# A change to a kernel

A Trainium2 kernel in Tile. Each change is traced through the code before it is run; then its result is given, and at the end why.

## The inputs

From the reference program:

~~~python
D_MODEL = 1024
BATCH = 1
SEQ = 256
DEPTH = 2
GRID_W = 64
CTX_LEN = 256
EPS = 1e-6
ROPE_BASE = 10000.0
Q_BLOCK = 128
F32 = jnp.float32
ML_HEADS = 4
ML_DH = 64
ML_W = ML_HEADS * ML_DH
ML_CHUNK = 128
ML_COLS = 4 * ML_W + 4 * ML_HEADS
MLA_HEADS = 4
MLA_Q_RANK = 192
MLA_KV_RANK = 128
MLA_NOPE = 64
MLA_ROPE = 32
MLA_V = 64
MLA_W = MLA_HEADS * MLA_V
MLA_COLS = MLA_Q_RANK + MLA_KV_RANK + MLA_ROPE
SW_HEADS = 4
SW_KV_HEADS = 2
SW_DH = 64
SW_WINDOW = 128
SW_BLOCK = 128
SW_W = SW_HEADS * SW_DH
SW_COLS = (SW_HEADS + 2 * SW_KV_HEADS) * SW_DH
LRU_W = 256
LRU_BLOCKS = 4
LRU_BW = LRU_W // LRU_BLOCKS
LRU_CONV = 4
LRU_C = 8.0
LRU_COLS = 2 * LRU_W
D_IN = ML_COLS + MLA_COLS + SW_COLS + LRU_COLS
D_MIX = ML_W + MLA_W + SW_W + LRU_W
COL_SPLITS = (ML_COLS, ML_COLS + MLA_COLS, ML_COLS + MLA_COLS + SW_COLS)
D_FF = 2816
N_EXPERTS = 8
TOP_K = 2
D_FF_EXPERT = 3584
kernel_name = 'hybrid_mlstm_mla_swa_rglru_moe_dit'
~~~

The reference program's inputs, by name, type and shape:

~~~text
x: float32 [1, 256, 1024]
c: float32 [1, 1024]
ctx: float32 [1, 256, 1024]
c_ctx: float32 [1024]
ada_w: float32 [2, 1024, 6144]
ada_b: float32 [2, 6144]
norm_mix: float32 [2, 1024]
norm_ffn: float32 [2, 1024]
w_in: float32 [2, 1024, 2416]
w_out: float32 [2, 1024, 1024]
ml_gate_b: float32 [2, 16]
ml_out_norm: float32 [2, 256]
mla_q_norm: float32 [2, 192]
mla_w_uq: float32 [2, 192, 384]
mla_kv_norm: float32 [2, 128]
mla_w_ukv: float32 [2, 128, 512]
mla_q_gain: float32 [2, 96]
mla_k_gain: float32 [2, 96]
sw_q_gain: float32 [2, 64]
sw_k_gain: float32 [2, 64]
sw_sink: float32 [2, 4]
lru_conv_w: float32 [2, 4, 256]
lru_conv_b: float32 [2, 256]
lru_wa: float32 [2, 2, 4, 64, 64]
lru_ba: float32 [2, 2, 256]
lru_wx: float32 [2, 2, 4, 64, 64]
lru_bx: float32 [2, 2, 256]
lru_lam: float32 [2, 2, 256]
ffn_w13: float32 [1, 1024, 5632]
ffn_w2: float32 [1, 2816, 1024]
moe_router: float32 [1, 1024, 8]
moe_router_b: float32 [1, 8]
moe_w13: float32 [1, 8, 1024, 7168]
moe_w2: float32 [1, 8, 3584, 1024]
~~~

## The kernel

This version passes the check below. Parts that the changes do not touch are left out, as marked.

~~~python
from contextlib import ExitStack, contextmanager
from itertools import chain
import numpy as np
import concourse.bass as bass
import concourse.tile as tile
from concourse import mybir
F32 = mybir.dt.float32
F32R = mybir.dt.float32r
I32 = mybir.dt.int32
AF = mybir.ActivationFunctionType
OP = mybir.AluOpType
AX = mybir.AxisListType
PSUM = bass.MemoryType.PSUM
D = 1024
KD = 8
NT = 512
CT, LT = slice(0, 256), slice(256, 512)
SEGS = (CT, LT)
EPS = 1e-6
D_FF = 2816
FE = 3584
NE = 8
CONST_COLS = {
# ... lines 24 to 28 left out
OFF, SPAN = {}, {}
# ... lines 30 to 36 left out
NCONST = _o
def shape_constants():
    c = np.zeros((128, NCONST), np.float32)
    def put(name, a):
        _, _, o, w = OFF[name]
        c[:a.shape[0], o:o + w] = a
# ... lines 43 to 52 left out
    def rope(dim):
        nf = dim // 4
        fr = (np.float32(10000.0) ** (-np.arange(nf, dtype=np.float32) / np.float32(nf))).astype(np.float32)
        cs = np.ones((4, 128, dim), np.float32)
        sn = np.zeros((4, 128, dim), np.float32)
        for h, q in enumerate((rows, cols)):
            a = q.astype(np.float32)[:, None] * fr[None, :]
            co, si = np.cos(a), np.sin(a)
            o = h * dim // 2
            cs[2:, :, o:o + dim // 2] = np.concatenate([co, co], 1).reshape(2, 128, -1)
            sn[2:, :, o:o + dim // 2] = np.concatenate([-si, si], 1).reshape(2, 128, -1)
        return [x.transpose(1, 0, 2).reshape(128, -1) for x in (cs, sn)]
    for n, dim in (("mla", 32), ("swa", 64)):
        cs, sn = rope(dim)
# ... lines 67 to 77 left out
    put("iota", np.tile(np.arange(320), (128, 1)))
    put("idx8", np.tile(np.arange(8), (128, 1)))
    put("rev8", np.tile(8 - np.arange(8), (128, 1)))
    put("tri8", np.tile((np.arange(8)[None, :] < np.arange(8)[:, None]).reshape(1, 64), (128, 1)))
    return c
class Parts:
    def __init__(self, tiles, n):
        self.tiles, self.n = tiles, n
    def __getitem__(self, ix):
        _, k, *rest = ix
        return self.tiles[k // self.n][(slice(None), k % self.n, *rest)]
class Net:
    def __init__(self, tc, I, out, dbg=None, stage=99):
        self.tc, self.nc, self.I, self.out, self.dbg, self.stage = tc, tc.nc, I, out, dbg or {}, stage
        self.es = ExitStack()
        self.cp = self.es.enter_context(tc.tile_pool(name="const", bufs=1))
        self.cst = {}
        self.n = self.nsplit = self.pool_lo = 0
    @contextmanager
    def psum(self, name, **tags):
        with self.tc.tile_pool(name=name, bufs=1, space=PSUM) as self.ps:
            self.banks = tags
            yield
    def dump(self, name, ap, rows=None):
        if name in self.dbg:
            dst = self.dbg[name]
            self.nc.sync.dma_start(dst, ap)
    def C(self, name):
        g, o, _, w = OFF[name]
        return self.cst[g][:, o:o + w]
    def load_consts(self, group, mk):
        a, b = SPAN[group]
        self.cst[group] = mk("c_" + group, (128, b - a))
        self.nc.scalar.dma_start(self.cst[group], self.I["consts"][:, a:b])
    def bank(self, tag="A"):
        self.n += 1
        if tag not in self.banks:
            tag = next(iter(self.banks))
        return self.ps.tile([128, 512], F32, name=f"bank{tag}{self.n}", tag=tag, bufs=self.banks[tag])
    def load_w(self, shape, name, *parts):
        r = self.wp.tile(shape, F32, name=name, tag="raw", bufs=self.nraw)
        for d, src in parts:
            self.nc.sync.dma_start(d(r), src)
        return r
    def split_w(self, raw, shape, name):
        n = shape[1] // 2
        sh = [128, n, shape[2]]
        his, los = [], []
        with self.tc.high_priority(offset=self.ahead):
            for i in range(2):
                src = raw[:, i * n:(i + 1) * n]
                hi = self.wp.tile(sh, F32R, name=name + "h", tag="whi", bufs=self.nhl)
                lo = self.wp.tile(sh, F32R, name=name + "l", tag="wlo", bufs=self.nhl)
# ... lines 131 to 135 left out
                los.append(lo)
        return Parts(his, n), Parts(los, n)
    def raw(self, name, shape):
        return self.wp.tile(list(shape), F32, name=name, tag="raw", bufs=self.nraw)
    def weights(self, shape, name, src):
        with self.tc.high_priority(offset=self.ahead):
            r = self.load_w(shape, name, (lambda t: t, src))
        return self.split_w(r, shape, name)
    def setup(self):
        nc, cp, I = self.nc, self.cp, self.I
        self.load_consts("base", lambda n, s: cp.tile(list(s), F32, name=n))
# ... lines 147 to 149 left out
        nc.gpsimd.memset(p2, 1.0)
        rr = lambda a: a.rearrange("(r p) -> r p", p=128)
        q = nc.scalar
        q.dma_start(p2[0:8], I["c"].rearrange("o (r p) -> (o r) p", p=128))
        q.dma_start(p2[8:16], rr(I["c_ctx"]))
        for l in range(2):
# ... lines 156 to 158 left out
            q.dma_start(p1[o + 16:o + 64], rr(I["ada_b"][l]))
        f = lambda a: a.flatten_outer_dims()
        g = nc.gpsimd
        g.dma_start(p2[16:32], I["lru_conv_w"].rearrange("l j (c p) -> (l j c) p", p=128))
        g.dma_start(p2[32:36], I["lru_conv_b"].rearrange("l (c p) -> (l c) p", p=128))
        g.dma_start(p2[36:44], I["lru_ba"].rearrange("l d (c p) -> (l d c) p", p=128))
        g.dma_start(p2[44:52], I["lru_bx"].rearrange("l d (c p) -> (l d c) p", p=128))
        g.dma_start(p2[52:60], I["lru_lam"].rearrange("l d (c p) -> (l d c) p", p=128))
        g.dma_start(p2[60:64], I["ml_out_norm"].rearrange("l (c p) -> (l c) p", p=128))
        g.dma_start(p2[64:66], I["mla_kv_norm"])
        g.dma_start(p2[66:68], I["mla_q_norm"][:, 0:128])
        g.dma_start(p2[68:70, 0:64], I["mla_q_norm"][:, 128:192])
        g.dma_start(p2[70:72, 0:64], I["mla_q_gain"][:, 0:64])
        g.dma_start(p2[72:74, 0:64], I["mla_k_gain"][:, 0:64])
        g.dma_start(p2[74:76, 96:112], I["ml_gate_b"])
        self.pc1 = cp.tile([128, 128], F32, name="pc1")
        self.pc2 = cp.tile([128, 128], F32, name="pc2")
        for src, dst in ((p2, self.pc2), (p1, self.pc1)):
            b = self.bank()
            nc.tensor.transpose(b[:, 0:128], src, self.ident)
            nc.vector.tensor_copy(dst, b[:, 0:128])
        self.eps = cp.tile([128, 1], F32, name="eps")
        nc.vector.memset(self.eps, EPS)
        self.rowp = cp.tile([128, 2, 196], F32, name="rowp")
        o = 0
        for n, a, w in (("sw_q_gain", 0, 64), ("sw_k_gain", 0, 64), ("mla_q_gain", 64, 32), ("mla_k_gain", 64, 32),
                        ("sw_sink", 0, 4)):
            s = I[n][:, a:a + w]
            g.dma_start(self.rowp[:, :, o:o + w],
                        bass.AP(tensor=s.tensor, offset=s.offset, ap=[[0, 128], [s.shape[1] if a == 0 and w in (64, 4) else 96, 2], [1, w]]))
            o += w
        sl = cp.tile([128, 16], F32, name="sl")
        c16 = self.pc2[:, 0:16]
        nc.scalar.activation(sl, c16, AF.Exp, scale=-1.0)
        nc.vector.tensor_scalar(sl, sl, 1.0, None, op0=OP.add)
        nc.vector.reciprocal(sl, sl)
        nc.vector.tensor_tensor(sl, sl, c16, op=OP.mult)
        self.stat = cp.tile([128, 8, 4], F32R, name="stat")
        slv = sl.rearrange("p (s k) -> p k s", s=2)
        nc.scalar.activation(self.stat[:, :, 0:2], slv, AF.Copy)
        nc.vector.tensor_tensor(self.stat[:, :, 2:4], slv, self.stat[:, :, 0:2].bitcast(F32), op=OP.subtract)
        self.sl = sl
        self.mod = [cp.tile([128, 48, 2], F32, name=f"mod{l}") for l in range(2)]
        self.amod = {}
    def load_x(self):
        nc, cp = self.nc, self.cp
        self.xT = [cp.tile([128, NT], F32, name=f"xT{k}") for k in range(KD)]
        srcs = [self.I["ctx"], self.I["x"]]
        raws = []
        for s in range(2):
            raws.append(self.load_w([128, 2, D], f"xin{s}", (lambda t: t, srcs[s].rearrange("o (t p) d -> p (o t) d", p=128))))
        for k in range(KD):
            b = self.bank()
            for t in range(4):
                nc.tensor.transpose(b[:, t * 128:(t + 1) * 128], raws[t // 2][:, t % 2, k * 128:(k + 1) * 128], self.ident)
            if k % 2:
                nc.scalar.activation(self.xT[k], b, AF.Copy)
            else:
                nc.vector.tensor_copy(self.xT[k], b)
    def ada_src(self, l, n, u):
        return self.I["ada_w"][l, u * 512:(u + 1) * 512, n * 512:(n + 1) * 512].rearrange("(k p) c -> p k c", p=128)
    def ada_bias(self, l, n):
        o = l * 64 + 16 + 4 * n
        return self.pc1[:, o:o + 4].unsqueeze(2)
    def ada_chunk(self, l, n):
        nc = self.nc
        b = self.bank()
        for u in range(2):
            hi, lo = self.weights([128, 4, 512], "ada", self.ada_src(l, n, u))
            for k in range(4):
                for i, w in enumerate((hi, lo)):
                    nc.tensor.matmul(b[0:4], lhsT=self.stat[:, u * 4 + k, :], rhs=w[:, k, :],
                                     start=(u == 0 and k == 0 and i == 0), stop=(u == 1 and k == 3 and i == 1))
        row = self.wp.tile([4, 512], F32, name="adarow", tag="adat", bufs=1)
        nc.scalar.activation(row, b[0:4], AF.Copy)
        b2 = self.bank()
        for j in range(4):
            nc.tensor.matmul(b2[:, 2 * j:2 * j + 2], lhsT=row[:, j * 128:(j + 1) * 128],
                             rhs=self.C("sel4")[0:4], start=True, stop=True)
        nc.vector.tensor_tensor(self.mod[l][:, 4 * n:4 * n + 4, :], b2[:, 0:8].rearrange("p (j s) -> p j s", s=2),
                                self.ada_bias(l, n).to_broadcast([128, 4, 2]), op=OP.add)
    def ada_vec(self, l, n, mk, segs=(0, 1), pool_segs=()):
        nc = self.nc
        acc = mk("adaacc", (128, 2, 512))
        for u in range(2):
            r = mk("adav", (128, 4, 512))
            nc.sync.dma_start(r, self.ada_src(l, n, u))
            for k in range(4):
                for m in segs:
                    sc = self.sl[:, 8 * m + 4 * u + k:8 * m + 4 * u + k + 1]
                    a = acc[:, m]
                    first = u == 0 and k == 0
                    if m in pool_segs:
                        t = a
                        if not first:
                            t = mk("adat", (128, 512))
                        nc.gpsimd.tensor_scalar(t, r[:, k], sc, 1.0, op0=OP.mult, op1=OP.mult)
                        if not first:
                            nc.gpsimd.tensor_tensor(a, a, t, op=OP.add)
                    elif first:
                        nc.vector.tensor_scalar(a, r[:, k], sc, None, op0=OP.mult)
                    else:
                        nc.vector.scalar_tensor_tensor(a, r[:, k], sc, a, op0=OP.mult, op1=OP.add)
        m0, ns = segs[0], len(segs)
        with self.tc.high_priority():
            b = self.bank("C")
            for j in range(4):
                for m in segs:
                    nc.tensor.matmul(b[:, 2 * j + m:2 * j + m + 1], lhsT=acc[:, m, j * 128:(j + 1) * 128],
                                     rhs=self.C("ones")[:, 0:1], start=True, stop=True)
            nc.vector.tensor_tensor(self.mod[l][:, 4 * n:4 * n + 4, m0:m0 + ns],
                                    b[:, 0:8].rearrange("p (j s) -> p j s", s=2)[:, :, m0:m0 + ns],
                                    self.ada_bias(l, n).to_broadcast([128, 4, ns]), op=OP.add)
            if l == 1 and n >= 10:
                b = self.bank("C")
                nc.tensor.matmul(b, lhsT=self.C("ones"), rhs=acc[:, 0], start=True, stop=True)
                s = self.g2row[:, (n - 10) * 512:(n - 9) * 512]
                nc.vector.tensor_tensor(s, b, s, op=OP.add)
    def scale_mod(self, l, which, ns=2):
        a = self.cp.tile([128, 8, 2], F32, name=f"am{l}{which}")
        o = 8 + 24 * which
        g = self.pc1[:, l * 64 + 8 * which:l * 64 + 8 * which + 8].unsqueeze(2).to_broadcast([128, 8, ns])
        self.nc.vector.scalar_tensor_tensor(a[:, :, 0:ns], self.mod[l][:, o:o + 8, 0:ns], 1.0, g, op0=OP.add, op1=OP.mult)
        self.amod[l, which] = a
    def make_h(self, l, which, mk, segs=(0, 1)):
        nc = self.nc
        c0, c1 = (0 if 0 in segs else 256), 512
        w = c1 - c0
        t0 = c0 // 128
        acc = mk("sqa", F32)
        for k in range(KD):
            sq = acc if k == 0 else mk("sq", F32)
            nc.scalar.activation(sq[:, :w], self.xT[k][:, c0:c1], AF.Square)
            if k:
                (nc.gpsimd if k < KD - 1 else nc.vector).tensor_tensor(acc[:, :w], acc[:, :w], sq[:, :w], op=OP.add)
        b = self.bank()
        for t in range(w // 128):
            nc.tensor.matmul(b[:, t:t + 1], lhsT=acc[:, t * 128:(t + 1) * 128], rhs=self.C("ones")[:, 0:1], start=True, stop=True)
        rc = self.sm(f"rc{l}{which}", (128, 4))
        self.rstd(rc[:, t0:], b[:, 0:4 - t0], D)
        rs = self.bank()
        dg = mk("dgr", F32)
        for t in range(t0, 4):
            nc.vector.tensor_scalar(dg[:, t * 128:(t + 1) * 128], self.ident, rc[:, t:t + 1], None, op0=OP.mult)
        nc.tensor.matmul(rs[:, c0:], lhsT=self.C("ones"), rhs=dg[:, c0:], start=True, stop=True)
        a = self.amod[l, which]
        sh = 24 * which
        hh, hl = [], []
        for k in range(KD):
            h = mk(f"hh{k}", F32R)
            lo = mk(f"hl{k}", F32R)
            hA = mk("hA", F32)
            for s in segs:
                m = 1 - s
                c = SEGS[s]
                nc.vector.scalar_tensor_tensor(hA[:, c], self.xT[k][:, c], a[:, k, m:m + 1], rs[:, c], op0=OP.mult, op1=OP.mult)
                shc = self.mod[l][:, sh + k, m:m + 1]
                nc.scalar.activation(h[:, c], hA[:, c], AF.Identity, bias=shc)
                nc.vector.scalar_tensor_tensor(lo[:, c], hA[:, c], shc, h[:, c].bitcast(F32), op0=OP.add, op1=OP.subtract)
            hh.append(h)
            hl.append(lo)
        return hh, hl
    def mm3(self, out, whi, wlo, hhi, hlo, start, stop):
        t = self.nc.tensor
        t.matmul(out, lhsT=whi, rhs=hhi, start=start, stop=False)
        t.matmul(out, lhsT=whi, rhs=hlo, start=False, stop=False)
        t.matmul(out, lhsT=wlo, rhs=hhi, start=False, stop=stop)
    N2, N6 = 31, 7
    def T2(self, name, dt=F32, shape=(128, NT)):
        return self.mp.tile(list(shape), dt, name=name, tag="t2", bufs=self.N2)
    def T6(self, name, shape):
        return self.mp.tile(list(shape), F32, name=name, tag="t6", bufs=self.N6)
    def win_unit(self, l, segs, name):
        W = sum(w for _, _, w in segs)
        with self.tc.high_priority(offset=self.ahead):
            r = self.load_w([128, 8, W], name,
                            *[(lambda t, o=o, w=w: t[:, :, o:o + w],
                               self.I["w_in"][l, :, c:c + w].rearrange("(k p) c -> p k c", p=128)) for o, c, w in segs])
        return self.split_w(r, [128, 8, W], name)
    def proj_T(self, w, a, b, c0=0):
        hi, lo = w
        bk = self.bank()
        for k in range(KD):
            self.mm3(bk[0:b - a, c0:], hi[:, k, a:b], lo[:, k, a:b], self.hh[k][:, c0:], self.hl[k][:, c0:],
                     k == 0, k == KD - 1)
        return bk
    def proj_N(self, w, t, W):
        hi, lo = w
        bk = self.bank()
        T = self.nc.tensor
        s = slice(t * 128, (t + 1) * 128)
        for k in range(KD):
            T.matmul(bk[:, :W], lhsT=self.hh[k][:, s], rhs=hi[:, k, :], start=(k == 0), stop=False)
            T.matmul(bk[:, :W], lhsT=self.hh[k][:, s], rhs=lo[:, k, :], start=False, stop=False)
            T.matmul(bk[:, :W], lhsT=self.hl[k][:, s], rhs=hi[:, k, :], start=False, stop=(k == KD - 1))
        return bk
    def emit_y(self, i, y, c0):
        nc, mp = self.nc, self.mp
        hi = self.T2(f"yh{i}", F32R)
        lo = self.T2(f"yl{i}", F32R)
        nc.scalar.activation(hi[:, c0:], y[:, c0:], AF.Copy)
        nc.vector.tensor_tensor(lo[:, c0:], y[:, c0:], hi[:, c0:].bitcast(F32), op=OP.subtract)
        self.yh[i], self.yl[i] = hi, lo
    def rstd(self, out, ss, dim):
        V = self.nc.vector
        n = ss.shape[-1]
        x, u = (self.mp.tile([128, n], F32, name=f"nw{i}", tag=f"nw{i}", bufs=2) for i in range(2))
        yi = self.mp.tile([128, n], I32, name="nwi", tag="nwi", bufs=2)
# ... lines 367 to 374 left out
    def tables(self, l):
# ... lines 376 to 379 left out
        sw = mp.tile([128, 192], F32, name="gsw")
# ... lines 381 to 385 left out
        self.tab = mp.tile([128, 2, 4, 192], F32, name="tab")
# ... lines 387 to 390 left out
    def mlstm_gates(self, l, gs):
# ... lines 392 to 399 left out
        V = nc.vector
# ... lines 401 to 405 left out
        def scan(dst, d0, d1, init, op0, op1):
            V.tensor_tensor_scan(dst[0:32], d0(0, None), d1(0, None), init, op0=op0, op1=op1)
            r = dst[32:64]
            V.tensor_tensor_scan(r[:, CT][:, ::-1], d0(1, CT), d1(1, CT), init, op0=op0, op1=op1)
            V.tensor_tensor_scan(r[:, LT][:, ::-1], d0(1, LT), d1(1, LT), r[:, 0:1], op0=op0, op1=op1)
        def view(t):
            return lambda d, s: t[0:32] if d == 0 else t[32:64, s][:, ::-1]
        ones = lambda d, s: self.C("ones")[32 * d:32 * d + 32, 0:1].to_broadcast([32, 512 if d == 0 else 256])
        scan(bb, ones, view(lf), 0.0, OP.mult, OP.add)
        V.tensor_tensor(av, bi[0:64], bb, op=OP.subtract)
# ... lines 416 to 422 left out
        self.acol = mp.tile([128, 4, 64], F32, name="acol")
        self.emcol = mp.tile([128, 4, 64], F32, name="emcol")
# ... lines 425 to 427 left out
    def mlstm(self, l, full):
        nc, mp = self.nc, self.mp
        V = nc.vector
# ... lines 431 to 437 left out
        for h in range(4):
            hp = slice(64 * (h % 2), 64 * (h % 2) + 64)
            E = [self.T6(f"E{d}", (128, nsl, 128)) for d in range(2)]
# ... lines 441 to 488 left out
            for d in range(2):
# ... lines 490 to 497 left out
                den = mp.tile([128, nt], F32, name="den", tag="den", bufs=4)
# ... lines 499 to 504 left out
                else:
                    tmp = mp.tile([128, nt, 64], F32, name="htmp", tag="htmp", bufs=2)
# ... lines 507 to 511 left out
        ss = mp.tile([128, nt * 4], F32, name="hss")
# ... lines 513 to 525 left out
    def attend(self, i0, full, heads, sink=None):
        nc, mp = self.nc, self.mp
        V = nc.vector
# ... lines 529 to 531 left out
        for t in tt:
            nk = 2 if t < 2 else 4
            w = nk * 128
            sm = mp.tile([128, 4], F32, name="sm", tag="sm", bufs=4)
            ob = self.bank("B")
            nm = mp.tile([128, 4], F32, name="nm", tag="nm", bufs=4)
            for h, (qT, kT, vv, oc) in enumerate(heads):
# ... lines 539 to 541 left out
                if loc:
                    o = 5 - t
                    nc.tensor.matmul(b[:, o * 128:(o + 1) * 128], lhsT=self.ident,
                                     rhs=self.C("swa_m0" if t == 2 else "swa_m1"), start=False, stop=True)
                V.tensor_reduce(nm[:, h:h + 1], b[:, :w], axis=AX.X, op=OP.max)
                if sink is not None:
                    V.tensor_scalar(nm[:, h:h + 1], nm[:, h:h + 1], sink[:, h:h + 1], -1.0, op0=OP.max, op1=OP.mult)
                else:
                    V.tensor_scalar(nm[:, h:h + 1], nm[:, h:h + 1], -1.0, None, op0=OP.mult)
                P = self.T2("P")
                nc.scalar.activation(P[:, :w], b[:, :w], AF.Exp, bias=nm[:, h:h + 1], accum_out=sm[:, h:h + 1])
                bt = self.bank("B")
                for s in range(nk):
                    nc.tensor.transpose(bt[:, s * 128:(s + 1) * 128], P[:, s * 128:(s + 1) * 128], self.ident)
                PT = self.T2("PT")
# ... lines 557 to 563 left out
            if sink is not None:
                es = mp.tile([128, 4], F32, name="es", tag="es", bufs=2)
                V.tensor_tensor(es, nm, sink, op=OP.add)
                nc.scalar.activation(es, es, AF.Exp)
                V.tensor_tensor(sm, sm, es, op=OP.add)
# ... lines 569 to 584 left out
    def rope(self, dst, x, parts, t0, nf, tmp):
        nc = self.nc
        nt, nh, w = x.shape[1:]
        pr = lambda a: a.rearrange("p t h (a s f) -> p (t h a) s f", s=2, f=nf)
        nc.scalar.activation(pr(tmp), pr(x)[:, :, ::-1, :], AF.Copy)
        for a, z, o in parts:
            tb = lambda i: self.tab[:, i, t0:t0 + nt, o:o + w].unsqueeze(2).to_broadcast([128, nt, z - a, w])
            nc.gpsimd.tensor_tensor(tmp[:, :, a:z], tmp[:, :, a:z], tb(1), op=OP.mult)
            nc.vector.tensor_tensor(x[:, :, a:z], x[:, :, a:z], tb(0), op=OP.mult)
        nc.vector.tensor_tensor(dst, x, tmp, op=OP.add)
    def mla(self, l, full):
        nc, mp = self.nc, self.mp
        V = nc.vector
# ... lines 598 to 603 left out
        Q = self.T6("Q", (128, nq, 4, 96))
        K = self.T6("K", (128, 4, 4, 96))
# ... lines 606 to 620 left out
        kr = mp.tile([128, 4, 1, 32], F32, name="kr")
        V.tensor_copy(kr.rearrange("p t h c -> p (t h c)"), bk[:, 0:128])
        n1, n2 = 16, nq * 4
        ss = mp.tile([128, n1 + 2 * n2 + 4], F32, name="mss")
# ... lines 625 to 633 left out
        sq = mp.tile([128, 4, 32], F32, name="krsq")
# ... lines 635 to 638 left out
        def bc(a, z, w):
            return ss[:, a:z].unsqueeze(2).to_broadcast([128, z - a, w])
        V.tensor_tensor(Kv[:, :, 0:64], Kv[:, :, 0:64], bc(0, n1, 64), op=OP.mult)
        V.tensor_tensor(Qv[:, :, 0:64], Qv[:, :, 0:64], bc(n1, n1 + n2, 64), op=OP.mult)
# ... lines 643 to 647 left out
        self.rope(kr, kr, ((0, 1, 160),), 0, 8, mp.tile([128, 4, 1, 32], F32, name="krt"))
        nc.gpsimd.tensor_copy(K[:, :, :, 64:96], kr.to_broadcast([128, 4, 4, 32]))
        gq = mp.tile([96, 1], F32, name="gq")
        V.tensor_scalar(gq, self.pc2[0:96, 70 + l:71 + l], 96.0 ** -0.5, None, op0=OP.mult)
        heads = []
        for h in range(4):
# ... lines 654 to 662 left out
            nc.scalar.activation(kT, b[0:96], AF.Copy, scale=self.pc2[0:96, 72 + l:73 + l])
            heads.append((qT, kT, (lambda s, h=h: vm[:, s, h, :]), 64 * h))
        self.attend(2, full, heads)
    def swa(self, l, full):
        nc, mp = self.nc, self.mp
        V = nc.vector
        t0 = 0 if full else 2
        X = self.swx
# ... lines 671 to 673 left out
        ss = mp.tile([128, 24], F32, name="xss")
# ... lines 675 to 690 left out
        for kv in range(2):
            for g in range(2):
                p = slice(64 * kv, 64 * kv + 64)
                heads.append((xt[g][p], xt[2][p], (lambda s, kv=kv: self.swv[:, s, kv, :]), 64 * (2 * kv + g)))
        self.attend(4, full, heads, self.rowp[:, l, 192:196])
    def lru_params(self, l):
# ... lines 697 to 705 left out
        t = mp.tile([128, 4], F32, name="lamt")
        self.nsp = mp.tile([128, 8], F32, name="nsp")
# ... lines 708 to 714 left out
    def lru_gates(self, l):
        nc, mp = self.nc, self.mp
        V = nc.vector
        self.uc, self.sig = [], {}
        for c in range(2):
            u = self.uT[c].rearrange("p (s t) -> p s t", s=2)
            y = self.T2(f"uc{c}", shape=(128, 2, 256))
            cw = lambda j: self.pc2[:, 16 + l * 8 + j * 2 + c:17 + l * 8 + j * 2 + c]
            cb = self.pc2[:, 32 + 2 * l + c:33 + 2 * l + c]
            V.tensor_scalar(y, u, cw(2), cb, op0=OP.mult, op1=OP.add)
# ... lines 725 to 739 left out
    def lru_scan(self, l):
        nc, mp = self.nc, self.mp
        V = nc.vector
        sig, th, self.hsc = self.sig, {}, {}
        for c in range(2):
# ... lines 745 to 755 left out
            for d in range(2):
# ... lines 757 to 761 left out
                else:
                    rv = lambda x, s: x[:, s][:, ::-1]
                    V.tensor_tensor_scan(rv(h, CT), rv(a, CT), rv(b, CT), 0.0, op0=OP.mult, op1=OP.add)
                    V.tensor_tensor_scan(rv(h, LT), rv(a, LT), rv(b, LT), h[:, 0:1], op0=OP.mult, op1=OP.add)
                self.hsc[c, d] = h
    def lru_out(self, full):
        nc = self.nc
        c0 = 0 if full else 256
        cs = slice(c0, NT)
        for c in range(2):
            h = self.hsc[c, 0]
            nc.gpsimd.tensor_tensor(h[:, cs], h[:, cs], self.hsc[c, 1][:, cs], op=OP.add)
            nc.vector.tensor_tensor(h[:, cs], self.gg[c][:, cs], h[:, cs], op=OP.mult)
    def mixer(self, l, full):
        nc, mp = self.nc, self.mp
        A = nc.scalar.activation
        V = nc.vector
# ... lines 779 to 782 left out
        T = self.T2
# ... lines 784 to 836 left out
            b = self.proj_T(w, c * 128, c * 128 + 128, q0)
            t = T(f"qT{c}")
            A(t[:, q0:], b[:, q0:], AF.Copy, scale=0.125)
            self.qT.append(t)
        w = self.win_unit(l, [(0, 512, 256)], "wV")
        self.v = self.T6("v", (128, 4, 4, 65))
        nc.gpsimd.memset(self.v[:, :, :, 64:65], 1.0)
        for t in range(4):
            b = self.proj_N(w, t, 256)
            V.tensor_copy(self.v[:, t, :, 0:64], b[:, 0:256].rearrange("p (h c) -> p h c", c=64))
        self.mlstm_gates(l, tb)
        self.mlstm(l, full)
        w = self.win_unit(l, [(0, 1232, 128)], "wB")
        b = self.proj_T(w, 0, 128)
        self.ckvg, sc = T("ckvg"), T("sc")
        A(self.ckvg, b, AF.Copy, scale=self.pc2[:, 64 + l:65 + l])
        A(sc, b, AF.Square)
        b = self.bank("B")
        one = self.C("ones")[:, 0:1]
        for t in range(4):
            s = slice(t * 128, (t + 1) * 128)
            if t >= t0:
                nc.tensor.matmul(b[:, t:t + 1], lhsT=sa[:, s], rhs=one, start=True, stop=False)
                nc.tensor.matmul(b[:, t:t + 1], lhsT=sb[0:64, s], rhs=one[0:64], start=False, stop=True)
            nc.tensor.matmul(b[:, 4 + t:5 + t], lhsT=sc[:, s], rhs=one, start=True, stop=True)
        rs = self.mla_rs = mp.tile([128, 8], F32, name="mrs")
        self.rstd(rs[:, t0:4], b[:, t0:4], 192)
        self.rstd(rs[:, 4:8], b[:, 4:8], 128)
        w = self.win_unit(l, [(0, 1392, 256)], "wSq")
        self.swx = self.T6("swx", (128, 4, 6, 64))
        if not full:
            nc.gpsimd.memset(self.swx[:, 0:2, 0:4, :], 0.0)
        for t in range(t0, 4):
            b = self.proj_N(w, t, 256)
            A(self.swx[:, t, 0:4, :].rearrange("p (g k) c -> p k g c", g=2), b[:, 0:256].rearrange("p (k g c) -> p k g c", k=2, g=2), AF.Copy)
        w = self.win_unit(l, [(0, 1648, 256)], "wSk")
        self.swv = self.T2("swv", shape=(128, 4, 2, 64))
        for t in range(4):
            b = self.proj_N(w, t, 256)
            A(self.swx[:, t, 4:6, :], b[:, 0:128].rearrange("p (k c) -> p k c", k=2), AF.Copy)
            V.tensor_copy(self.swv[:, t], b[:, 128:256].rearrange("p (k c) -> p k c", k=2))
        for c in range(2):
            self.emit_y(6 + c, self.hsc[c, 0], q0)
        self.mla(l, full)
        self.swa(l, full)
    def w_out(self, l, full):
        nc = self.nc
        q0 = 0 if full else 256
        for u in range(4):
            hi, lo = self.weights([128, 8, 256], "wo", self.I["w_out"][l, :, u * 256:(u + 1) * 256].rearrange("(k p) c -> p k c", p=128))
            for j in range(2):
                m = 2 * u + j
                b = self.bank()
                for k in range(KD):
                    s = slice(j * 128, j * 128 + 128)
                    self.mm3(b[:, q0:], hi[:, k, s], lo[:, k, s], self.yh[k][:, q0:], self.yl[k][:, q0:], k == 0, k == KD - 1)
                for sg in ((0, 1) if full else (1,)):
                    c = SEGS[sg]
                    nc.vector.scalar_tensor_tensor(self.xT[m][:, c], b[:, c], self.mod[l][:, 16 + m, 1 - sg:2 - sg],
                                                   self.xT[m][:, c], op0=OP.mult, op1=OP.add)
    def ffn(self, l, fp):
        nc = self.nc
        w13, w2 = self.I["ffn_w13"][0], self.I["ffn_w2"][0]
        for f0, nf in ((0, 8), (8, 8), (16, 6)):
            uh, ul = [], []
            for p in range(nf // 2):
                c = (f0 + 2 * p) * 128
                ws = []
                for o, n in ((0, "wa"), (D_FF, "wg")):
                    ws.append(self.weights([128, 8, 256], n, w13[:, o + c:o + c + 256].rearrange("(k p) c -> p k c", p=128)))
                for j in range(2):
                    s = slice(j * 128, j * 128 + 128)
                    bs = []
                    for hi, lo in ws:
                        b = self.bank()
                        for k in range(KD):
                            self.mm3(b, hi[:, k, s], lo[:, k, s], self.hh[k], self.hl[k], k == 0, k == KD - 1)
                        bs.append(b)
                    sg = fp.tile([128, NT], F32, name="sg", tag="sg", bufs=2)
                    nc.scalar.activation(sg, bs[1], AF.Silu)
                    u = fp.tile([128, NT], F32, name="u", tag="u", bufs=2)
                    nc.vector.tensor_tensor(u, bs[0], sg, op=OP.mult)
                    hi = fp.tile([128, NT], F32R, name="uh", tag="uT", bufs=18)
                    lo = fp.tile([128, NT], F32R, name="ul", tag="uT", bufs=18)
                    nc.scalar.activation(hi, u, AF.Copy)
                    nc.vector.tensor_tensor(lo, u, hi.bitcast(F32), op=OP.subtract)
                    uh.append(hi)
                    ul.append(lo)
            for q in range(4):
                hi, lo = self.weights([128, nf, 256], "w2", w2[f0 * 128:(f0 + nf) * 128, q * 256:(q + 1) * 256]
                                      .rearrange("(k p) c -> p k c", p=128))
                for j in range(2):
                    m = 2 * q + j
                    s = slice(j * 128, j * 128 + 128)
                    b = self.bank()
                    for k in range(nf):
                        self.mm3(b, hi[:, k, s], lo[:, k, s], uh[k], ul[k], k == 0, k == nf - 1)
                    for sg in range(2):
                        c = SEGS[sg]
                        nc.vector.scalar_tensor_tensor(self.xT[m][:, c], b[:, c], self.mod[l][:, 40 + m, 1 - sg:2 - sg],
                                                       self.xT[m][:, c], op0=OP.mult, op1=OP.add)
    U2 = 29
    def S2(self, name, dt=F32, shape=(128, NT)):
        return self.mp.tile(list(shape), dt, name=name, tag="u2", bufs=self.U2)
    def sm(self, name, shape, dt=F32):
        return self.mp.tile(list(shape), dt, name=name)
    def route(self):
        nc = self.nc
        V = nc.vector
        rt = self.sm("rt", (128, 8, 8))
        nc.gpsimd.dma_start(rt, self.I["moe_router"][0].rearrange("(k p) e -> p k e", p=128))
        rb = self.sm("rb", (128, 8))
        s = self.I["moe_router_b"]
        nc.gpsimd.dma_start(rb, bass.AP(tensor=s.tensor, offset=s.offset, ap=[[0, 128], [1, 8]]))
        rh, rl = self.sm("rh", (128, 8, 8), F32R), self.sm("rl", (128, 8, 8), F32R)
        nc.scalar.activation(rh, rt, AF.Copy)
        V.tensor_tensor(rl, rt, rh.bitcast(F32), op=OP.subtract)
        lg = self.sm("lg", (128, 2, 8))
        b = self.bank()
        for t in range(2):
            c = slice(256 + t * 128, 384 + t * 128)
            o = b[:, t * 8:t * 8 + 8]
            for k in range(KD):
                nc.tensor.matmul(o, lhsT=self.hh[k][:, c], rhs=rh[:, k], start=(k == 0), stop=False)
                nc.tensor.matmul(o, lhsT=self.hh[k][:, c], rhs=rl[:, k], start=False, stop=False)
                nc.tensor.matmul(o, lhsT=self.hl[k][:, c], rhs=rh[:, k], start=False, stop=(k == KD - 1))
        b8 = lambda a: a.unsqueeze(1).to_broadcast([128, 2, 8])
        c8 = lambda a: a.unsqueeze(2).to_broadcast([128, 2, 8])
        V.tensor_tensor(lg, b[:, 0:16].rearrange("p (t e) -> p t e", e=8), b8(rb), op=OP.add)
        rev = self.C("rev8")
        m = self.sm("m12", (128, 2, 2))
        oh = [self.sm(f"oh{i}", (128, 2, 8)) for i in range(2)]
        tm, mx = self.sm("tm8", (128, 2, 8)), self.sm("mx", (128, 2))
        for i in range(2):
            V.tensor_reduce(m[:, i], lg, axis=AX.X, op=OP.max)
            V.tensor_tensor(tm, lg, c8(m[:, i]), op=OP.is_equal)
            V.tensor_tensor(tm, tm, b8(rev), op=OP.mult)
            V.tensor_reduce(mx, tm, axis=AX.X, op=OP.max)
            V.tensor_tensor(oh[i], b8(rev), c8(mx), op=OP.is_equal)
            if i == 0:
                V.scalar_tensor_tensor(lg, oh[0], -3.0e38, lg, op0=OP.mult, op1=OP.add)
        g = self.sm("g12", (128, 2, 2))
        V.tensor_tensor(g[:, 1], m[:, 1], m[:, 0], op=OP.subtract)
        nc.scalar.activation(g[:, 1], g[:, 1], AF.Exp)
        V.tensor_scalar(g[:, 0], g[:, 1], 1.0, None, op0=OP.add)
        V.reciprocal(g[:, 0], g[:, 0])
        V.tensor_tensor(g[:, 1], g[:, 1], g[:, 0], op=OP.mult)
        inf = self.sm("inf", (128, 3, 2, 8))
        V.tensor_tensor(inf[:, 0], oh[0], oh[1], op=OP.add)
        b = self.bank()
        ones = self.C("ones")
        mk = inf[:, 0]
        for t in range(2):
            nc.tensor.matmul(b[:, 0:8], lhsT=ones, rhs=mk[:, t], start=(t == 0), stop=(t == 1))
        nc.tensor.matmul(b[:, 8:16], lhsT=self.C("utri"), rhs=mk[:, 0], start=True, stop=True)
        nc.tensor.matmul(b[:, 16:24], lhsT=ones, rhs=mk[:, 0], start=True, stop=False)
        nc.tensor.matmul(b[:, 16:24], lhsT=self.C("utri"), rhs=mk[:, 1], start=False, stop=True)
        cp = self.sm("cntpos", (128, 24))
        V.tensor_copy(cp, b[:, 0:24])
# ... lines 996 to 1064 left out
    def gather(self, blocks):
        nc = self.nc
        W = sum(64 if hv else 128 for _, _, hv in blocks)
        G = self.mp.tile([128, 2, 256], F32R, name="G", tag="G", bufs=2)
        o = 0
        res = []
        for r, base, hv in blocks:
# ... lines 1072 to 1075 left out
            gt = self.mp.tile([128, 256], F32R, name="GT", tag="GT", bufs=5)
            b = self.bank("B")
            for t in range(2):
                src = G[:, t, o:o + n].bitcast(F32)
                if hv:
                    g2 = self.mp.tile([128, 2, 64], F32, name="g2", tag="g2", bufs=2)
# ... lines 1082 to 1085 left out
            x = self.mp.tile([128, 8, 1 if hv else 2, 128], F32R, name="xe", tag="xs" if hv else "xe", bufs=3 if hv else 2)
            res.append(dict(r=r, hv=hv, o=o, n=n, gt=gt, x=x))
            o += n
        for k in range(KD):
# ... lines 1090 to 1095 left out
            for i, q in enumerate(res):
# ... lines 1097 to 1100 left out
                else:
                    nc.vector.tensor_copy(dst, src)
        return res
    def passes(self, out, x, hv, hi, lo, start, stop):
        t = self.nc.tensor
        if hv:
            t.matmul(out, lhsT=x[0], rhs=hi, start=start, stop=False)
            t.matmul(out, lhsT=x[0], rhs=lo, start=False, stop=stop)
        else:
            t.matmul(out, lhsT=x[0], rhs=hi, start=start, stop=False)
            t.matmul(out, lhsT=x[0], rhs=lo, start=False, stop=False)
            t.matmul(out, lhsT=x[1], rhs=hi, start=False, stop=stop)
    def up(self, blocks, j):
        nc = self.nc
        V = nc.vector
# ... lines 1116 to 1164 left out
    def down(self, blocks, q, st):
        hi, lo = self.weights([128, 2, D], "w2", self.I["moe_w2"][0][bass.ds(self.reg[blocks[0]["r"]], 1), q * 256:(q + 1) * 256, :]
                              .rearrange("o (k p) c -> p (o k) c", p=128))
        if q == 0:
            st[:] = [[self.bank("B") for _ in range(2)] for _ in blocks]
        for bl, ys in zip(blocks, st):
            u = bl["u"][q // 2]
            for k in range(2):
                for c in range(2):
                    s = slice(c * 512, c * 512 + 512)
                    self.passes(ys[c], [x[:, 2 * (q % 2) + k] for x in u], bl["hv"], hi[:, k, s], lo[:, k, s],
                                q == 0 and k == 0, q == 13 and k == 1)
    def scatter(self, blocks, st):
        nc = self.nc
        V = nc.vector
        r0 = blocks[0]["r"]
        for c in range(2):
            ys = []
            for y in st:
                yh, yl = self.S2("yh", F32R), self.S2("yl", F32R)
                nc.scalar.activation(yh, y[c], AF.Copy)
                V.tensor_tensor(yl, y[c], yh.bitcast(F32), op=OP.subtract)
                ys.append((yh, yl))
            for t in range(2):
                b = self.bank("B")
                for i, bl in enumerate(blocks):
                    g = bl["gt"][:, t * 128:(t + 1) * 128]
                    nc.tensor.matmul(b, lhsT=g, rhs=ys[i][0], start=(i == 0), stop=False)
                    nc.tensor.matmul(b, lhsT=g, rhs=ys[i][1], start=False, stop=(i == len(blocks) - 1))
                a = self.acc[t][c]
                V.scalar_tensor_tensor(a, b, self.inf[:, 2, t, r0:r0 + 1], a, op0=OP.mult, op1=OP.add)
    def expert(self, blocks):
        st = []
        for j in range(7):
            yield self.up(blocks, j)
        for q in range(14):
            if q == 13:
                self.down(blocks, q, st)
                yield self.scatter(blocks, st)
            else:
                self.down(blocks, q, st)
                if q == 0:
                    self.turn(blocks)
                yield
    def moe(self):
        nc = self.nc
        self.route()
        self.tokens()
        a = self.gather([(0, 0, False), (0, 128, True), (5, 0, True)])
        b = self.gather([(6, 0, True), (1, 0, False)])
        big = self.expert(a[0:2])
        few = chain(self.expert(a[2:3]), self.expert(b[0:1]))
        for _ in big:
            for _ in range(2):
                next(few, None)
        todo = b[1:2]
        for nxt in ((2, 3), (4, 7), ()):
            for i, x in enumerate(todo):
                last = i == len(todo) - 1
                for j, _ in enumerate(self.expert([x])):
                    if last and j == 12 and nxt:
                        todo = self.gather([(r, 0, r > 4) for r in nxt])
        more = nc.values_load(self.pi[0:1, 8:9], min_val=0, max_val=1,
                              skip_runtime_bounds_check_because="a comparison's result")
        with self.tc.If(more > 0):
            for r, base, hv in ((0, 192, True), (1, 128, False), (2, 128, True), (5, 64, True), (6, 64, True)):
                for _ in self.expert(self.gather([(r, base, hv)])):
                    pass
        out = self.out
        for t in range(2):
            for c in range(2):
                a = self.acc[t][c]
                nc.vector.tensor_tensor(a, a, self.g2row[:, c * 512:(c + 1) * 512], op=OP.mult)
                nc.vector.tensor_tensor(a, a, self.xt[t][c], op=OP.add)
                nc.sync.dma_start(out[t * 128:(t + 1) * 128, c * 512:(c + 1) * 512], a)
    def ada_mix(self, name, shape):
        if name == "adav":
            return self.raw(name, shape)
        return self.wp.tile(list(shape), F32, name=name, tag=name, bufs=1)
    def ffn_h(self, fp):
        return lambda n, dt: fp.tile([128, NT], dt, name=n, tag="t2", bufs=21)
    def run(self):
        tc = self.tc
        pool = tc.tile_pool
        self.g2row = self.cp.tile([128, D], F32, name="g2row")
        s = self.I["ada_b"]
        self.nraw, self.nhl, self.ahead = 3, 4, 400
        with pool(name="weights", bufs=1) as self.wp:
            with pool(name="mix0", bufs=1) as self.mp, self.psum("pmix0", A=3, B=4, C=1):
                self.setup()
                self.nc.gpsimd.dma_start(self.g2row, bass.AP(tensor=s.tensor, offset=s.offset + 6 * D + 5 * D, ap=[[0, 128], [1, D]]))
                self.load_x()
                for n in range(4):
                    self.ada_chunk(0, n)
                self.scale_mod(0, 0)
                self.load_consts("mix", self.sm)
                self.hh, self.hl = self.make_h(0, 0, self.T2)
                self.mixer(0, True)
                for n in range(4, 12):
                    self.ada_vec(0, n, self.ada_mix, pool_segs=(1,))
                self.ahead = 0
                if "y" in self.dbg:
                    self.dump_y("y")
                self.w_out(0, True)
            self.ahead = 400
            self.scale_mod(0, 1)
            with pool(name="ffn0", bufs=1) as fp, pool(name="ffn0s", bufs=1) as self.mp, self.psum("pffn", A=7, C=1):
                self.hh, self.hl = self.make_h(0, 1, self.ffn_h(fp))
                self.ffn(0, fp)
                for n in range(12):
                    self.ada_vec(1, n, lambda nm, sh: fp.tile(list(sh), F32, name=nm, tag=nm, bufs=2), (0, 1) if n < 4 else (0,), (1,))
                self.scale_mod(1, 0)
                self.scale_mod(1, 1, 1)
            with pool(name="mix1", bufs=1) as self.mp, self.psum("pmix1", A=3, B=5):
                self.load_consts("mix", self.sm)
                self.hh, self.hl = self.make_h(1, 0, self.T2)
                self.mixer(1, False)
                if "y1" in self.dbg:
                    self.dump_y("y1", 256)
                self.w_out(1, False)
        if self.stage >= 3:
            self.nraw, self.nhl, self.pool_lo = 4, 4, 6
            with pool(name="wmoe", bufs=1) as self.wp, pool(name="moe", bufs=1) as self.mp, self.psum("pmoe", A=8):
                self.load_consts("moe", self.sm)
                self.hh, self.hl = self.make_h(1, 1, self.S2, (1,))
                self.moe()
        self.es.close()
    def dump_y(self, name, c0=0):
        for k in range(8):
            t = self.T2("t")
            self.nc.vector.tensor_tensor(t[:, c0:], self.yh[k][:, c0:].bitcast(F32), self.yl[k][:, c0:].bitcast(F32), op=OP.add)
            self.nc.sync.dma_start(self.dbg[name][k][:, c0:], t[:, c0:])
def kernel(**inputs):
    import concourse.bacc as bacc
    from concourse.bass_utils import run_bass_kernel_spmd
    nc = bacc.Bacc("TRN2", target_bir_lowering=False, num_devices=1)
    arrays = {k: np.ascontiguousarray(v) for k, v in inputs.items()}
    arrays["consts"] = shape_constants()
    I = {k: nc.dram_tensor(f"in_{k}_dram", a.shape, mybir.dt.from_np(a.dtype), kind="ExternalInput").ap()
         for k, a in arrays.items()}
    out = nc.dram_tensor("out_0_dram", (256, D), F32, kind="ExternalOutput").ap()
    with tile.TileContext(nc) as tc:
        Net(tc, I, out).run()
    r = run_bass_kernel_spmd(nc, [{f"in_{k}_dram": a for k, a in arrays.items()}], core_ids=[0])
    return r.results[0]["out_0_dram"].reshape(1, 256, D)
~~~

## The check

Each version is built for the chip and then run in the instruction-level simulator with its race detector on. The run must end, and the outputs must be finite and agree with the reference within bounds. A version can fail by a data race, a semaphore race, a deadlock, NaN or inf, wrong values, a read of memory that it has not written, or a refusal by the build. The simulator fills memory that was never written with NaN and refuses most reads of bytes that still belong to an earlier tile. Tile gives a tile its slot at its first write; tiles of one tag take their slots in the order in which the code first writes them, while other ready work may be reordered; a deadlock over slots is found when the kernel is built.

## Change 1, to the kernel above

~~~diff
--- before.py
+++ after.py
@@ -220,9 +220,9 @@
     def ada_bias(self, l, n):
         o = l * 64 + 16 + 4 * n
         return self.pc1[:, o:o + 4].unsqueeze(2)
-    def ada_chunk(self, l, n):
+    def ada_chunk(self, l, n, tag="A"):
         nc = self.nc
-        b = self.bank()
+        b = self.bank(tag)
         for u in range(2):
             hi, lo = self.weights([128, 4, 512], "ada", self.ada_src(l, n, u))
             for k in range(4):
@@ -231,7 +231,7 @@
                                      start=(u == 0 and k == 0 and i == 0), stop=(u == 1 and k == 3 and i == 1))
         row = self.wp.tile([4, 512], F32, name="adarow", tag="adat", bufs=1)
         nc.scalar.activation(row, b[0:4], AF.Copy)
-        b2 = self.bank()
+        b2 = self.bank(tag)
         for j in range(4):
             nc.tensor.matmul(b2[:, 2 * j:2 * j + 2], lhsT=row[:, j * 128:(j + 1) * 128],
                              rhs=self.C("sel4")[0:4], start=True, stop=True)
@@ -894,7 +894,7 @@
                     c = SEGS[sg]
                     nc.vector.scalar_tensor_tensor(self.xT[m][:, c], b[:, c], self.mod[l][:, 16 + m, 1 - sg:2 - sg],
                                                    self.xT[m][:, c], op0=OP.mult, op1=OP.add)
-    def ffn(self, l, fp):
+    def ffn(self, l, fp, mk):
         nc = self.nc
         w13, w2 = self.I["ffn_w13"][0], self.I["ffn_w2"][0]
         for f0, nf in ((0, 8), (8, 8), (16, 6)):
@@ -922,6 +922,9 @@
                     nc.vector.tensor_tensor(lo, u, hi.bitcast(F32), op=OP.subtract)
                     uh.append(hi)
                     ul.append(lo)
+            if f0 == 0:
+                for n in (10, 11):
+                    self.ada_vec(l, n, mk)
             for q in range(4):
                 hi, lo = self.weights([128, nf, 256], "w2", w2[f0 * 128:(f0 + nf) * 128, q * 256:(q + 1) * 256]
                                       .rearrange("(k p) c -> p k c", p=128))
@@ -1237,10 +1240,6 @@
                 nc.vector.tensor_tensor(a, a, self.g2row[:, c * 512:(c + 1) * 512], op=OP.mult)
                 nc.vector.tensor_tensor(a, a, self.xt[t][c], op=OP.add)
                 nc.sync.dma_start(out[t * 128:(t + 1) * 128, c * 512:(c + 1) * 512], a)
-    def ada_mix(self, name, shape):
-        if name == "adav":
-            return self.raw(name, shape)
-        return self.wp.tile(list(shape), F32, name=name, tag=name, bufs=1)
     def ffn_h(self, fp):
         return lambda n, dt: fp.tile([128, NT], dt, name=n, tag="t2", bufs=21)
     def run(self):
@@ -1260,8 +1259,8 @@
                 self.load_consts("mix", self.sm)
                 self.hh, self.hl = self.make_h(0, 0, self.T2)
                 self.mixer(0, True)
-                for n in range(4, 12):
-                    self.ada_vec(0, n, self.ada_mix, pool_segs=(1,))
+                for n in range(4, 10):
+                    self.ada_chunk(0, n, "C")
                 self.ahead = 0
                 if "y" in self.dbg:
                     self.dump_y("y")
@@ -1270,9 +1269,10 @@
             self.scale_mod(0, 1)
             with pool(name="ffn0", bufs=1) as fp, pool(name="ffn0s", bufs=1) as self.mp, self.psum("pffn", A=7, C=1):
                 self.hh, self.hl = self.make_h(0, 1, self.ffn_h(fp))
-                self.ffn(0, fp)
+                mk = lambda nm, sh: fp.tile(list(sh), F32, name=nm, tag=nm, bufs=2)
+                self.ffn(0, fp, mk)
                 for n in range(12):
-                    self.ada_vec(1, n, lambda nm, sh: fp.tile(list(sh), F32, name=nm, tag=nm, bufs=2), (0, 1) if n < 4 else (0,), (1,))
+                    self.ada_vec(1, n, mk, (0, 1) if n < 4 else (0,))
                 self.scale_mod(1, 0)
                 self.scale_mod(1, 1, 1)
             with pool(name="mix1", bufs=1) as self.mp, self.psum("pmix1", A=3, B=5):
~~~

### Trace

1. The hunks, in order.
- `ada_chunk` gains `tag="A"`; `b = self.bank(tag)`. Touches the PSUM tag of the accumulation bank.
- `b2 = self.bank(tag)`: the second bank takes the same tag.
- `ffn` gains `mk`.
- In `ffn`, at `f0 == 0`: `ada_vec(l, n, mk)` for n = 10, 11, default `segs=(0, 1)`, `pool_segs=()`. Touches `fp` tags adaacc and adav, PSUM tag C, `mod[0][:, 40:48]`.
- `ada_mix` is removed, and with it the `wp` tag adaacc and the [128, 512] adat tiles.
- In mix0: `ada_chunk(0, n, "C")` for n = 4..9 replaces `ada_vec` for n = 4..11. Touches tags raw, whi, wlo, adat, PSUM C (one slot), `mod[0][:, 16:40]`.
- In ffn0: `mk` is named and passed; the layer-1 `ada_vec` loses `pool_segs=(1,)`.

2. Do `b` and `b2` deadlock each other on the single C slot of `pmix0` (A=3, B=4, C=1)? For n = 4: `b` gets the slot at its first matmul, takes 16 matmuls into `b[0:4]`, and its only reader is `nc.scalar.activation(row, b[0:4], AF.Copy)`. `b2` is first written by the matmul with `lhsT=row[...]`, which needs `row` anyway, so `b` is already released. `b2` is read once, by the `tensor_tensor` into `mod`. For n = 5, `b` waits for that read. The chain b4, b2_4, b5, ..., b2_9 follows code order, and n = 9 ends alike. `row` (adat, one slot) of chunk n+1 waits for the four `b2` matmuls of chunk n, which come earlier. No cycle inside the chain. Banks: 3+4+1 = 8, unchanged.

3. Written-bits in the reused bank. `b` starts with `start=(u == 0 and k == 0 and i == 0)`, and no other group opens in that bank until `stop`. Each `b2` matmul has `start=True, stop=True` on its own two columns. The Trainium skill ("PSUM — Partial Sum Buffer") states that such a matmul clears bits, not data, so columns 0:2 survive the writes to 2:4, 4:6, 6:8. `b2[:, 0:8]` is wholly written on 128 partitions before its read. Stale contents of the bank play no part.

4. Who writes each part of `mod[0]` before its first read? Chunk n writes rows 4n:4n+4.
- `w_out(0)` reads `16 + m`, rows 16..23: n = 4, 5, written just above in `run`.
- `make_h(0, 1)` reads `sh + k`, rows 24..31: n = 6, 7.
- `scale_mod(0, 1)` reads `o = 32`, rows 32:40: n = 8, 9.
- `ffn` reads `40 + m`, rows 40..47: n = 10, 11, now written under `if f0 == 0`, before `for q in range(4)`. Trip q = 0 reads rows 40, 41; q = 3 reads 46, 47; both columns are written because `segs=(0, 1)`.
All 48 rows have a writer earlier in the code.

5. Do the two routes give the same column order? `ada_vec` puts `sl[:, 8m+...]` in column m. `ada_chunk` uses `stat`, built from `slv = sl.rearrange("p (s k) -> p k s", s=2)`: rows are hi0, hi1, lo0, lo1, folded by `sel4`. The lines that fill `sel4` are left out. `w_out` reads column `1 - sg`, as `make_h` reads `m = 1 - s` from rows 0..15, which the same function with the same `sel4` fills; so chunks 4..9 follow the convention their readers use. The bias offset `l*64 + 16 + 4n` is 32 for n = 4 and 52 for n = 9, inside `p1[o + 16:o + 64]`. The product is (hi+lo)·(hi+lo), so precision is not lost.

6. Can the added weight traffic close a cycle over raw (3), whi (4), wlo (4)? Six chunks add 12 raw, 24 whi and 24 wlo tiles between the mixer's last unit `wSk` and `wo`. Each raw tile is read only by its split; outside its split, each hi/lo pair only by the matmuls of its chunk. One chunk holds at most 4 whi tiles, and u = 0's two are released after their 8 matmuls. Slots go out in code order, so chunk 4's first whi waits for a mixer weight whose readers are `proj_N` matmuls earlier in the code; none of them needs a C bank in the printed lines. `w_out` waits for chunk 9's tiles, which need nothing from `w_out`. The `high_priority(offset=self.ahead)` blocks change priority only. The bodies of `split_w` and parts of `mixer` are left out. Sizes: raw [128, 4, 512] is 8 KiB, each half 4 KiB, shapes already under these tags.

7. The `ada_vec` calls inside `ffn`. `self.banks` is A=7, C=1, so `bank("C")` exists. n = 10: `acc` takes adaacc slot 1 of 2, `r` takes both adav slots for u = 0, 1; the vector ops release them. n = 11 takes adaacc slot 2 and reuses adav. `b` gets eight single-column matmuls, columns 0..7, all read by `b[:, 0:8]`. `if l == 1 and n >= 10` is false for l = 0, so `g2row` is untouched. These calls depend only on the DMA, `sl`, `ones` and `pc1`. The `w2` banks at q = 0..3 hold A slots until the `mod` rows exist, but the C matmuls need no A slot. The 16 uT tiles of f0 = 0 stay within 18. The wait therefore resolves.

8. Layer-1 calls follow in code order on adaacc, adav and C, behind n = 10, 11. With `pool_segs=()`, segment 1 for n = 0..3 takes the vector branch: `tensor_scalar` when first, then `scalar_tensor_tensor(a, r[:, k], sc, a)`. All inputs are fp32 SBUF starting at partition 0, so no two inputs sit in different quadrants. Consecutive vector ops of one segment read and write the same `a`; Tile tracks that dependency and emits the semaphore. The GpSimd ops removed carried no hand-written waits.

9. Space. `wp` loses adaacc (4 KiB) and adat shrinks to the [4, 512] row, 2 KiB as before. `fp` loses adat (2 × 2 KiB) and keeps adaacc and adav at two slots. Nothing grows. `ada_mix` has no printed caller left, and `ffn` has one caller, updated.

10. Weighing. No step led to a fault. The riskiest new accesses are `b2 = self.bank(tag)` on the single C slot, closed by `nc.scalar.activation(row, b[0:4], AF.Copy)` being the last read of `b`, and the read of `mod[l][:, 40 + m]`, closed by the `ada_vec` calls standing before the q loop. The remaining doubt is a slot deadlock through left-out lines. The forecast is that the version passes.

Verdict before the run: it passes the check (chance of passing: 85 in 100).

### Result

The version passed the check.

## Why change 1 passed

A near version read memory that it had not written, or went out of bounds:

~~~text
RuntimeError: Attempt to read data for sbuf tensor mod0_117 (id: 16) accessed memory that's uninitialized
~~~

From that version to this one:

~~~diff
--- before.py
+++ after.py
@@ -895,5 +895,5 @@
                     nc.vector.scalar_tensor_tensor(self.xT[m][:, c], b[:, c], self.mod[l][:, 16 + m, 1 - sg:2 - sg],
                                                    self.xT[m][:, c], op0=OP.mult, op1=OP.add)
-    def ffn(self, l, fp):
+    def ffn(self, l, fp, mk):
         nc = self.nc
         w13, w2 = self.I["ffn_w13"][0], self.I["ffn_w2"][0]
@@ -923,4 +923,7 @@
                     uh.append(hi)
                     ul.append(lo)
+            if f0 == 0:
+                for n in (10, 11):
+                    self.ada_vec(l, n, mk)
             for q in range(4):
                 hi, lo = self.weights([128, nf, 256], "w2", w2[f0 * 128:(f0 + nf) * 128, q * 256:(q + 1) * 256]
@@ -1267,8 +1270,6 @@
             with pool(name="ffn0", bufs=1) as fp, pool(name="ffn0s", bufs=1) as self.mp, self.psum("pffn", A=7, C=1):
                 self.hh, self.hl = self.make_h(0, 1, self.ffn_h(fp))
-                self.ffn(0, fp)
                 mk = lambda nm, sh: fp.tile(list(sh), F32, name=nm, tag=nm, bufs=2)
-                for n in (10, 11):
-                    self.ada_vec(0, n, mk)
+                self.ffn(0, fp, mk)
                 for n in range(12):
                     self.ada_vec(1, n, mk, (0, 1) if n < 4 else (0,))
~~~

The weakest place is the last two chunks of `mod[0]`. The loop in mix0 shrinks from `range(4, 12)` to `range(4, 10)`, and chunk n writes `4 * n:4 * n + 4`, so rows 40 to 47 leave mix0 unwritten. `ffn` reads them as `self.mod[l][:, 40 + m, 1 - sg:2 - sg]` from the first trip of `for q in range(4)`.

The rule comes from the code and the check: the writer must stand before the first reader in code order, because Tile draws a dependency from an earlier write to a later read, and most reads of bytes never written, this one among them, are refused. `if f0 == 0: for n in (10, 11): self.ada_vec(l, n, mk)` stands just above the q loop and fills both columns with the default `segs=(0, 1)`.

The near version called `self.ffn(0, fp)` first and `self.ada_vec(0, n, mk)` after it. Its message names an uninitialized read of `mod0_117`; it does not name the reader, which is likely this `scalar_tensor_tensor` at m = 0. On a chip that order would scale the feed-forward output by stale SBUF bytes (not run). The original kernel was safe because `range(4)` and `range(4, 12)` together wrote all twelve chunks in mix0.

The single C slot holds because `b` is last read into `row` before `b2` is first written.

The trace in hindsight. The forecast was right. Step 4 decided it: it mapped rows 40 to 47 to n = 10, 11 and placed their writer before the q loop, the very order the near version lacked.

Step 9 is loosely worded but true in "adat shrinks to the [4, 512] row, 2 KiB as before": only the largest shape under the tag shrinks, and the slot was 2 KiB per partition for [128, 512] and stays 2 KiB. Step 9's "`fp` loses adat (2 × 2 KiB)" and the counts 12, 24, 24 in step 6 recount correctly.

Step 5 rested on the left-out `sel4`, step 6 on left-out lines of `split_w` and `mixer`. The pass settles both: no slot deadlock at build, and values within bounds.

To carry over. When a change moves or shortens the loop that fills slices of a shared tile such as `mod[l]`, list each reader's rows and confirm that a writer of those rows and columns stands earlier in code order, including readers inside functions called before the moved loop.
